# A change to a kernel

A Trainium2 kernel in raw Bass. Each change is traced through the code before it is run; then its result is given, and at the end why.

## The inputs

From the reference program:

~~~python
D_MODEL = 1024
BATCH = 1
SEQ = 1024
DEPTH = 1
DEC_BATCH = 8
DEC_SEQ = 8
PAST_LEN = 2048
PAGE_SIZE = 128
D_ATTN = D_MODEL // 2
D_CONV = D_MODEL - D_ATTN
HEAD_DIM = 64
N_HEADS = D_ATTN // HEAD_DIM
N_KV_HEADS = 2
KV_DIM = N_KV_HEADS * HEAD_DIM
WINDOW = 128
BLOCK = 128
CONV_WIDTH = 31
CONV_GROUPS = 8
MEM_LEN = 256
MEM_HEADS = 4
MEM_HEAD_DIM = D_MODEL // MEM_HEADS
N_GROUPS = 4
EXPERTS_PER_GROUP = 8
N_EXPERTS = N_GROUPS * EXPERTS_PER_GROUP
TOP_K = 2
D_EXPERT = D_MODEL // 4
D_IN = D_ATTN + 2 * KV_DIM + 2 * D_CONV
EPS = 1e-6
NEG_INF = -1e30
kernel_name = 'hymba_swa_conformer_hmoe_step'
~~~

The reference program's inputs, by name, type and shape:

~~~text
x_prompt: float32 [1, 1024, 1024]
x_sample: float32 [8, 8, 1024]
cache_swa_k: float32 [1, 8, 128, 2, 64]
cache_swa_v: float32 [1, 8, 128, 2, 64]
state_conv: float32 [1, 8, 30, 512]
cache_mem_k: float32 [1, 8, 256, 4, 256]
cache_mem_v: float32 [1, 8, 256, 4, 256]
mem_prompt: float32 [1, 256, 1024]
norm_mix_g: float32 [1, 1024]
w_in: float32 [1, 1024, 1792]
q_norm_g: float32 [1, 64]
k_norm_g: float32 [1, 64]
attn_sinks: float32 [1, 8]
conv_dw_w: float32 [1, 31, 512]
conv_dw_b: float32 [1, 512]
conv_ln_g: float32 [1, 512]
conv_ln_b: float32 [1, 512]
w_out: float32 [1, 1024, 1024]
norm_xa_g: float32 [1, 1024]
norm_mem_g: float32 [1, 1024]
w_mq: float32 [1, 1024, 1024]
w_mk: float32 [1, 1024, 1024]
w_mv: float32 [1, 1024, 1024]
mq_norm_g: float32 [1, 256]
mk_norm_g: float32 [1, 256]
w_mo: float32 [1, 1024, 1024]
norm_ffn_g: float32 [1, 1024]
w_router_group: float32 [1, 1024, 4]
b_router_group: float32 [1, 4]
w_router_expert: float32 [1, 1024, 32]
b_router_expert: float32 [1, 32]
w_exp_gate: float32 [1, 32, 1024, 256]
w_exp_up: float32 [1, 32, 1024, 256]
w_exp_down: float32 [1, 32, 256, 1024]
~~~

## The kernel

This version passes the check below. Parts that the changes do not touch are left out, as marked.

~~~python
import numpy as np
import concourse.bass as bass
from concourse import mybir
from contextlib import ExitStack
D = 1024
DC = D // 128
SEQ, DEC_B, DEC_T = 1024, 8, 8
NS = DEC_B * DEC_T
NTOK = SEQ + NS
HEADS, HD, KVH = 8, 64, 2
CONV, TAPS = 512, 31
CC = CONV // 128
# ... lines 13 to 15 left out
NG, EPG = 4, 8
NE, FE = 32, 256
# ... lines 18 to 23 stand in the diff
CONSTS = [("ident", 128), ("mean", 128), ("dist", 256), ("dist_s", 192), ("tri", 128), ("ones", 128),
          ("iota", 128), ("tri33", 33), ("tok", NT), ("thr", 8), ("o16", OVER)]
# ... lines 26 to 31 left out
def shape_constants():
    c = np.zeros((128, NCONST), np.float32)
    p = np.arange(128)
    def put(name, v):
        c[:v.shape[0], CAT[name][0]:CAT[name][1]] = v
# ... lines 37 to 44 left out
    put("dist_s", np.concatenate([np.where(dc < 128, dc, MASKED), np.where(same & (dn >= 0), dn, MASKED)], 1))
    put("tri", (p[:, None] < p[None, :]) * 1.0)
    put("ones", np.ones((128, 128)))
# ... lines 48 to 56 stand in the diff
    return c
def rows_of(s):
    return NS if s == 0 else 128
def build(nc, i, o):
    f32 = mybir.dt.float32
    i32 = mybir.dt.int32
# ... lines 63 to 66 left out
    with ctx:
        def sb(name, cols, dt=f32, rows=128):
            return ctx.enter_context(nc.sbuf_tensor(name, [rows, cols], dt))
        def sem(name):
            return ctx.enter_context(nc.semaphore(name))
        W = sb("W", 38912)
        RIN, ROUT, RMQ, RMO = 0, 14336, 22528, 30720
        G = sb("G", 12800)
# ... lines 75 to 79 left out
        sink8 = sb("sink8", 8)
        br_bc = sb("br_bc", 36)
        dwT = sb("dwT", CC * TAPS)
        LG = sb("LG", NT * 36)
# ... lines 84 to 90 stand in the diff
        st = sb("st", 96)
        def view(base, off, *dims):
            n = int(np.prod(dims))
            v = base[:, off:off + n]
            if len(dims) == 2:
                return v.rearrange("p (a b) -> p a b", a=dims[0])
            if len(dims) == 3:
                return v.rearrange("p (a b c) -> p a b c", a=dims[0], b=dims[1])
            if len(dims) == 4:
                return v.rearrange("p (a b c d) -> p a b c d", a=dims[0], b=dims[1], c=dims[2])
            return v
# ... lines 102 to 109 left out
        XR = [view(G, 4096 + 1024 * r, D) for r in range(4)]
# ... lines 111 to 119 left out
        S = view(W, RMO, HEADS, 256)
# ... lines 121 to 157 left out
        tri, ones, iota, tri33, tok, thr, o16 = (rc(n) for n in ("tri", "ones", "iota", "tri33", "tok", "thr", "o16"))
        _r = [512]
        def rt(*dims):
            v = view(G, _r[0], *dims)
            _r[0] += int(np.prod(dims))
            return v
        down8, R_M1, R_M2, RT9, R_T9, R_PG, R_E2 = rt(8), rt(NT), rt(NT), rt(NT), rt(NT), rt(NT), rt(NT)
        R_OG, R_K4, R_EG = rt(NT, NG), rt(NT, NG), rt(NT, NG)
        R_SEL, R_T8, R_K8, R_O1, R_O2 = (rt(NT, EPG) for _ in range(5))
        RO, RP3 = rt(2 * NT, NE), rt(2 * NT, NE)
        RM3, RA3 = rt(NT, NE), rt(NT, NE)
        RM, RA = RM3.rearrange("p t e -> p (t e)"), RA3.rearrange("p t e -> p (t e)")
# ... lines 170 to 176 stand in the diff
        ZG = [view(W, ROUT + 1024 * r, D) for r in range(2)]
        HG = [view(W, ROUT + 2048 + 1024 * r, DC, 128) for r in range(2)]
        YB = [view(W, ROUT + 4096 + 1024 * r, D) for r in range(2)]
# ... lines 180 to 193 stand in the diff
            return t[SEQ:NTOK, :] if s == 0 else t[(s - 1) * 128:s * 128, :]
        def x_rows(s):
# ... lines 196 to 198 left out
        def ring(name, n):
            return [sem(f"{name}{r}") for r in range(n)]
        M = {n: sem(n) for n in """c_in small_in wmk_in wmv_in win_in wout_in wmq_in wmo_in dist_in wr_in skv_in rconst_in
# ... lines 202 to 208 left out
            conv_tap halo ln1_done xc_ready ln_sq ln_diag ln3_done ln2_done lnr_ready ln_rs v_act ln_exp ct_ready wo_done x1_ready
            mkb_used mvb_used
# ... lines 211 to 217 stand in the diff
            "q2_ssq": ("qk_ssq", 2 + 2 * NT),
# ... lines 219 to 249 left out
            "r_ov": ("r_arg", 3),
# ... lines 251 to 266 stand in the diff
        for name, first in ALIAS.items():
            while first in ALIAS:
                first = ALIAS[first]
            M[name] = M[first]
# ... lines 271 to 277 stand in the diff
            return ap[:, None, :].to_broadcast([ap.shape[0], n, ap.shape[1]])
        def key_range(s):
            return (0, 192) if s == 0 else (128, 256) if s == 1 else (0, 256)
        def load_expert(eng, e, u, landed):
            if isinstance(e, int):
                g, up, dn = i["w_exp_gate"][0, e], i["w_exp_up"][0, e], i["w_exp_down"][0, e]
            else:
                g, up, dn = (i[n][0, bass.ds(e, 1)].rearrange("o a b -> (o a) b")
                             for n in ("w_exp_gate", "w_exp_up", "w_exp_down"))
            eng.dma_start(WGU[u][:, :, 0:FE], g.rearrange("(c p) n -> p c n", p=128)).then_inc(landed, 16)
            eng.dma_start(WGU[u][:, :, FE:2 * FE], up.rearrange("(c p) n -> p c n", p=128)).then_inc(landed, 16)
            eng.dma_start(WD[u], dn.rearrange("(c p) n -> p c n", p=128)).then_inc(landed, 16)
        def load_rows(eng, dst, src, landed):
# ... lines 291 to 300 stand in the diff
            kc = i["consts"]
# ... lines 302 to 312 left out
            for dst, name, n in ((GMK, "mk_norm_g", MHD), (gk_bc[:, :], "k_norm_g", HD), (sink_bc[:, :], "attn_sinks", HEADS),
                                 (br_bc[:, 0:NG], "b_router_group", NG), (br_bc[:, NG:36], "b_router_expert", NE)):
                sp.dma_start(dst, i[name].to_broadcast([128, n])).then_inc(M["small_in"], 16)
            mem = i["mem_prompt"][0]
            for m in range(2):
                sp.dma_start(XR[m], mem[m * 128:(m + 1) * 128, :]).then_inc(x_in[m], 16)
            load_rows(sp, w_mk, i["w_mk"][0], M["wmk_in"])
            load_rows(sp, w_mv, i["w_mv"][0], M["wmv_in"])
            for s in range(2):
                sp.dma_start(XR[s + 2][0:rows_of(s), :], x_rows(s)).then_inc(x_in[s + 2], 16)
# ... lines 323 to 331 left out
            sp.dma_start(DIST_S[0:NS, :], kc[0:NS, CAT["dist_s"][0]:CAT["dist_s"][1]]).then_inc(M["skv_in"], 16)
            sp.wait_ge(M["mv_done"], 4)
            wo = i["w_out"][0]
            for kv in range(2):
                sp.dma_start(w_out[64 * kv:64 * kv + 64, 0:4, :],
                             wo[256 * kv:256 * kv + 256, :].rearrange("(j p) n -> p j n", p=64)).then_inc(M["wout_in"], 16)
            sp.dma_start(w_out[:, 4:8, :], wo[512:1024, :].rearrange("(c p) n -> p c n", p=128)).then_inc(M["wout_in"], 16)
# ... lines 339 to 345 stand in the diff
            for it in range(NT + 2):
                s1, s3 = it, it - 2
                if s3 >= 0:
                    sp.wait_ge(M["x1_ready"], 2 * s3 + 2)
                    k = (s3 + 2) % 4
                    sp.dma_start(tok_rows(x1_d, s3), XR[k][0:rows_of(s3), :]).then_inc(x1_out[k], 16)
                if 2 <= it + 2 < NT:
# ... lines 353 to 357 left out
                    sp.dma_start(XR[k], x_rows(it + 2)).then_inc(x_in[k], 16)
# ... lines 359 to 383 left out
                if s3 == 6 or s3 == 7:
                    s = s3 - 6
                    sp.wait_ge(x1_out[s], 32)
                    sp.dma_start(XR[s][0:rows_of(s), :], tok_rows(x1_d, s)).then_inc(x1_in[s], 16)
# ... lines 388 to 393 left out
            for it in range(NT + 2):
                s1, s2, s3 = it, it - 1, it - 2
                if it == 0:
# ... lines 397 to 403 stand in the diff
                    if it + 2 == 3:
                        sp.wait_ge(x1_out[3], 32)
                    sp.dma_start(XR[k], tok_rows(x1_d, it + 2)).then_inc(x1_in[k], 16)
                if s2 == 0:
                    for b in range(2, DEC_B):
                        sp.wait_ge(M["mvb_used"], b - 1)
# ... lines 410 to 416 stand in the diff
                        load_expert(sp, e, e, wexp_in[e])
                if s1 == NT - 1:
                    sp.wait_ge(M["mq_done"], AFTER["mq_done"] + 2 * NT)
                    load_expert(sp, 2, 2, wexp_in[2])
            sp.wait_ge(M["mo_done"], AFTER["mo_done"] + 2 * NT)
            load_expert(sp, 3, 3, wexp_in[3])
# ... lines 423 to 461 stand in the diff
        @block.gpsimd
        def _(pool):
# ... lines 464 to 466 left out
            def rsqrt(src, dst, rs_sem, mul):
                pool.tensor_scalar(dst, src, mul, EPS, ALU.mult, ALU.add).then_inc(M["mean_eps"], 1)
# ... lines 469 to 471 left out
                pool.tensor_tensor(dst, dst, half, ALU.pow).then_inc(M[rs_sem], 1)
# ... lines 473 to 498 left out
            for it in range(NT + 2):
# ... lines 500 to 508 left out
                if s1 + 1 < NT:
# ... lines 510 to 553 stand in the diff
            pe.wait_ge(M["small_in"], 16 * 16)
# ... lines 555 to 875 left out
            def turn_rows(n, u, rows_in, count, banks=(0, 1)):
                pe.wait_ge(rows_in, count)
                for half in range(2):
                    for c in range(4):
                        k = 4 * half + c
                        mm = pe.transpose(B[half][:, c * 128:(c + 1) * 128], ZG[u][:, k * 128:(k + 1) * 128], ident)
                    yield mm
            def gate_up(u, par):
                for c in range(DC):
                    mm = pe.matmul(B[2 + par][:, :], HG[par][:, c, :], WGU[u][:, c, :], start=(c == 0), stop=(c == DC - 1))
                return mm
            def down(u, par):
                for half in range(2):
# ... lines 889 to 914 stand in the diff
                mm.then_inc(M["zt4_done"], 1)
            pe.wait_ge(M["hg_ready"], 2)
            pe.wait_ge(wexp_in[0], 48)
# ... lines 918 to 950 stand in the diff
            act.activation(cvec[:, 0:NV], B[6][:, 0:NV], ACT.Copy).then_inc(M["vec_ready"], 1)
            act.activation(view(dwT, 0, CC, TAPS), B[6][:, 64:192].rearrange("p (c t) -> p c t", c=CC)[:, :, 0:TAPS], ACT.Copy).then_inc(M["vec_ready"], 1)
# ... lines 953 to 974 left out
            for it in range(NT + 2):
                s1, s2, s3 = it, it - 1, it - 2
                if 0 <= s2 < NT:
# ... lines 978 to 981 left out
                    act.activation(QT[:, :, 0:n2], B[6][:, :].rearrange("p (j t) -> p j t", j=4)[:, :, 0:n2], ACT.Copy, scale=cvec[:, V_GQ:V_GQ + 1]).then_inc(M["qT_ready"], 1)
# ... lines 983 to 995 left out
                    act.activation(st[0:n2, 74:82], st[0:n2, 66:74], ACT.Exp).then_inc(M["s_exp"], 1)
                if 0 <= s3:
# ... lines 998 to 1002 left out
                    act.activation(TMP[:, 0:CC * n3], Y[s3].rearrange("p c t -> p (c t)"), ACT.Exp, scale=-1.0).then_inc(M["ln_exp"], 1)
                if s1 < NT:
# ... lines 1005 to 1010 left out
                    act.activation(U[0:n1, :], B[4][0:n1, :], ACT.Exp, scale=-1.0).then_inc(M["ub_exp"], 1)
# ... lines 1012 to 1059 left out
            for it in range(NT + 2):
                s1, s2, s3 = it, it - 1, it - 2
                if 0 <= s3:
                    n3 = rows_of(s3)
                    act.wait_ge(M["x2_ready"], AFTER["x2_ready"] + 2 * s3 + 2)
                    act.activation(SQ2[0:n3, :], XR[s3 % 4][0:n3, :], ACT.Square, accum_out=st[0:n3, 40:41]).then_inc(M["z3_sq"], 1)
# ... lines 1066 to 1096 left out
                if s1 + 1 < NT:
# ... lines 1098 to 1102 left out
                    act.activation(SQ3[0:rows_of(nxt), :], XR[nxt % 4][0:rows_of(nxt), :], ACT.Square,
                                   accum_out=st[0:rows_of(nxt), (nxt + NT + 2) % 2:(nxt + NT + 2) % 2 + 1]).then_inc(M["x_sq"], 1)
            act.wait_ge(M["r_arg"], 1)
# ... lines 1106 to 1136 stand in the diff
            steps = [0]
            def link(ins):
                steps[0] += 1
                ins.then_inc(M["dve"], 1)
                dve.wait_ge(M["dve"], steps[0])
# ... lines 1142 to 1159 left out
            for m in range(2):
# ... lines 1161 to 1167 left out
                dve.tensor_reduce(st[:, 4:8], Z.rearrange("p (h d) -> p h d", h=MH), X, ALU.add).then_inc(M["mk_ssq"], 1)
# ... lines 1169 to 1177 left out
                for half in range(2):
                    dve.tensor_tensor(MK_N[:, 2 * half:2 * half + 2, :], B[2 + half][:, :].rearrange("p (h d) -> p h d", h=2),
                                      bc(st[:, 8 + 2 * half:10 + 2 * half], MHD, 2), ALU.mult).then_inc(M["mk_normed"], 1)
                dve.wait_ge(M["mk_normed"], 2 * m + 2)
                dve.tensor_tensor(MK_N, MK_N, bc(GMK, MH, 1), ALU.mult).then_inc(M["mkn_ready"], 1)
                dve.wait_ge(M["mkt_done"], 2 * m + 2)
                dve.tensor_copy(MKT[:, 4:8, m * 128:(m + 1) * 128], B[7][:, :].rearrange("p (c t) -> p c t", c=4)).then_inc(M["mktD_ready"], 1)
            def conv_taps(s, k0, k1):
                n = rows_of(s)
                base = CC * TAPS * s
                for k in range(k0, k1):
# ... lines 1189 to 1196 left out
                    if tap == 0:
                        dve.tensor_scalar(y, src, w, cvec[:, V_DWB + c:V_DWB + c + 1], ALU.mult, ALU.add).then_inc(M["conv_tap"], 1)
                    else:
                        dve.wait_ge(M["conv_tap"], base + k - CC + 1)
# ... lines 1201 to 1339 left out
            for it in range(NT + 2):
# ... lines 1341 to 1366 left out
                if 0 <= s3:
# ... lines 1368 to 1372 left out
                    dve.tensor_scalar(Z3[0:n3, :], XR[s3 % 4][0:n3, :], st[0:n3, 41:42], None, ALU.mult).then_inc(M["z3_ready"], 1)
                if 0 <= s2 < NT:
# ... lines 1375 to 1386 left out
                    dve.tensor_tensor(S2[0:n2, :, :], S2[0:n2, :, :], bc(st[0:n2, 82:86], MEM, 2), ALU.mult).then_inc(M["p2_ready"], 1)
# ... lines 1388 to 1399 left out
                if 0 <= s3:
                    for half in range(2):
                        dve.wait_ge(M["z3t_done"], 2 * s3 + half + 1)
                        if s3:
                            dve.wait_ge(M["rt_done"], s3)
                        src = B[half][:, :].rearrange("p (c t) -> p c t", c=4)[:, :, 0:n3]
                        dve.tensor_tensor(H3[:, 4 * half:4 * half + 4, 0:n3], src, gain(V_FFN + 4 * half, 4, n3), ALU.mult).then_inc(M["h3_ready"], 1)
                    dve.wait_ge(M["rt_done"], s3 + 1)
                    if s3 == 0:
                        dve.wait_ge(M["moved_out"], 64)
                    dve.tensor_tensor(LG[0:n3, 36 * s3:36 * s3 + 36], B[2][0:n3, 0:36], br_bc[0:n3, :], ALU.add).then_inc(M["lg_ready"], 1)
                if s1 < NT:
                    dve.wait_ge(M["q2_sq"], AFTER["q2_sq"] + 2 * s1 + 2)
                    if s1:
                        dve.wait_ge(M["q2_rs"], AFTER["q2_rs"] + s1)
                    dve.tensor_reduce(st[0:n1, 32:36], Z[0:n1, :].rearrange("p (h d) -> p h d", h=MH), X, ALU.add).then_inc(M["q2_ssq"], 1)
# ... lines 1416 to 1421 left out
                    for half in range(2):
                        dve.tensor_tensor(QN2[0:n1, 2 * half:2 * half + 2, :], B[4 + half][0:n1, :].rearrange("p (h d) -> p h d", h=2),
                                          bc(st[0:n1, 36 + 2 * half:38 + 2 * half], MHD, 2), ALU.mult).then_inc(M["q2n_ready"], 1)
                if 0 <= s2 < NT:
                    xr = XR[s2 % 4]
                    for k, half in enumerate((1, 0)):
                        dve.wait_ge(M["mo_done"], AFTER["mo_done"] + 2 * s2 + k + 1)
                        cols = slice(512 * half, 512 * half + 512)
                        dve.tensor_tensor(xr[0:n2, cols], B[2 + half][0:n2, :], xr[0:n2, cols], ALU.add).then_inc(M["x2_ready"], 1)
# ... lines 1431 to 1442 left out
            dve.tensor_tensor(R_EG, lgG, bc(R_M1, NG, 2), ALU.subtract).then_inc(M["r_arg"], 1)
# ... lines 1444 to 1456 left out
            dve.tensor_tensor(R_E2, R_M2, R_M1, ALU.subtract).then_inc(M["r_arg"], 1)
# ... lines 1458 to 1462 left out
            for k, oh in enumerate((R_O1, R_O2)):
                for g in range(NG):
                    dst = RO[:, k * NT:(k + 1) * NT, g * EPG:(g + 1) * EPG]
# ... lines 1466 to 1472 left out
            dve.tensor_tensor(RTOT, RA3[:, NT - 1, :], RM3[:, NT - 1, :], ALU.add).then_inc(M["r_mask"], 1)
# ... lines 1474 to 1477 left out
            dve.tensor_copy(ROV[0:32, :], R_CNT[0:32, 0:1].to_broadcast([32, 128])).then_inc(M["r_ov"], 1)
# ... lines 1479 to 1492 left out
            link(dve.tensor_scalar(R_BASE, R_BASE, float(NE - 1), None, ALU.add))
            link(dve.tensor_tensor(R_BASE, R_BASE, R_EXP, ALU.subtract))
            link(dve.tensor_scalar(R_FL, R_FL, 1.0, None, ALU.min))
# ... lines 1496 to 1502 stand in the diff
            a.then_inc(M["r_rows"], 1)
            link(dve.tensor_tensor(RE3, bc(o16, NE, 2), bc(RBASE[:, 1:33], OVER, 1), ALU.is_ge))
            link(dve.tensor_reduce(R_EID, RE3, X, ALU.add))
            link(dve.tensor_scalar(R_EID, R_EID, float(NE - 1), None, ALU.min))
# ... lines 1507 to 1568 stand in the diff
        "norm_ffn_g", "w_router_group", "b_router_group", "w_router_expert", "b_router_expert",
        "w_exp_gate", "w_exp_up", "w_exp_down"]
_OUTS = [("y_p", (1, SEQ, D)), ("y_s", (DEC_B, DEC_T, D)), ("swa_k_p", (1, 1, 128, KVH, HD)), ("swa_v_p", (1, 1, 128, KVH, HD)),
# ... lines 1572 to 1585 left out
    for name, shape in _OUTS:
# ... lines 1587 to 1590 left out
~~~

## The check

Each version is built for the chip and then run in the instruction-level simulator with its race detector on. The run must end, and the outputs must be finite and agree with the reference within bounds. A version can fail by a data race, a semaphore race, a deadlock, NaN or inf, wrong values, a read of memory that it has not written, or a refusal by the build. The simulator fills memory that was never written with NaN and refuses most reads of bytes that still belong to an earlier tile.

## Change 1, to the kernel above

~~~diff
--- before.py
+++ after.py
@@ -18,6 +18,10 @@
 NT = 9
 OVER = 16
 NSLOT = NE + OVER
+NB = NE + 1
+PASSES, PER_PASS = 4, 8
+CRING = 6
+PAD_TOK, PAD_ROW = 4096.0, 60000.0
 EPS = 1e-6
 MASKED = 1e30
 SCALE, MSCALE = HD ** -0.5, MHD ** -0.5
@@ -48,9 +52,9 @@
     put("iota", np.tile(p[None, :], (128, 1)))
     put("tri33", (np.arange(32)[:, None] < np.arange(33)[None, :]) * 1.0)
     tok = np.zeros((128, NT))
-    tok[:NS, 0] = SEQ + t
+    tok[:NS, 0] = SEQ + t - PAD_TOK
     for s in range(1, NT):
-        tok[:, s] = (s - 1) * 128 + p
+        tok[:, s] = (s - 1) * 128 + p - PAD_TOK
     put("tok", tok)
     put("thr", np.tile(128.0 * np.arange(1, 9)[None, :], (128, 1)))
     put("o16", np.tile(np.arange(OVER)[None, :], (128, 1)))
@@ -84,7 +88,7 @@
         WR = sb("WR", DC * 36)
         gates = sb("gates", 2 * NT)
         idxs = sb("idxs", 4, i32)
-        slot_i = sb("slot_i", 2 * NT, i32)
+        rows_i = sb("rows_i", PASSES * 2 * NT, i32)
         idx_i = sb("idx_i", NSLOT, i32)
         eid_i = sb("eid_i", OVER + 1, i32)
         mhalf = sb("mhalf", 1)
@@ -170,7 +174,10 @@
         RTOT, R_CNT, R_GT, ROV, RBASE = rt(NE), rt(1), rt(8), rt(128), rt(33)
         R_RANK, R_EXP, R_BASE, R_FL, R_ROW = (rt(2 * NT) for _ in range(5))
         RG8, RE3, R_EID = rt(2 * NT, 8), rt(OVER, NE), rt(OVER)
+        R_GE, R_PM = rt(PASSES + 1, 2 * NT), rt(PASSES, 2 * NT)
+        assert _r[0] <= 4096
         RR, RQ = view(G, 9216, 2 * NT, 128), view(G, 11520, 2 * NT, NSLOT)
+        gm = dwT[:, 0:PASSES * 2 * NT]
         SLOT = [0, 6144, RMQ, RMO]
         WGU = [view(W, a, DC, 2 * FE) for a in SLOT]
         WD = [view(W, a + 4096, 2, D) for a in SLOT]
@@ -180,14 +187,13 @@
         EB = [view(W, ROUT + 6144 + 256 * r, FE) for r in range(2)]
         AB = [view(W, ROUT + 6656 + 256 * r, FE) for r in range(2)]
         AT = [view(W, ROUT + 7168 + 256 * r, 2, 128) for r in range(2)]
-        CX = [view(W, RIN + 1024 * r, D) for r in range(2)]
-        CY = [view(W, RIN + 2048 + 1024 * r, D) for r in range(4)]
-        CO = [view(W, RIN + 6144 + 1024 * r, D) for r in range(2)]
+        XS = [view(G, a, D) for a in (0, 1024, 2048, 3072, 8192)] + [XR[s % 4] for s in range(5, NT)]
+        CY = [view(W, a + 1024 * r, D) for a in (12288, 28672, 36864) for r in range(2)]
         B = [ctx.enter_context(nc.psum_tensor(f"bank{k}", [128, 512], f32)) for k in range(8)]
         x1_d = nc.dram_tensor("x1_scratch", [NTOK, D], f32).ap()
         x2_d = nc.dram_tensor("x2_scratch", [NTOK, D], f32).ap()
         z3_d = nc.dram_tensor("z3_scratch", [NTOK, D], f32).ap()
-        y_d = nc.dram_tensor("y_scratch", [NSLOT * 128, D], f32).ap()
+        y_d = [nc.dram_tensor(f"y_scratch{g}", [PER_PASS * 128 + (OVER * 128 if g == PASSES - 1 else 0), D], f32).ap() for g in range(PASSES)]
         xs_flat = i["x_sample"].rearrange("b t d -> (b t) d")
         xp_flat = i["x_prompt"].rearrange("b t d -> (b t) d")
         def tok_rows(t, s):
@@ -211,7 +217,7 @@
             z3_sq z3_rs z3_ready z3_out z3t_done h3_ready rt_done lg_ready
             r_arg r_exp ex_chain r_pref route_ready
             idx_copied gather_go zt4_done hg_ready gu_done gu_exp ab_ready at_done at_ready dn_done yb_readyA yb_readyD
-            co_ready co_done dve""".split()}
+            comb_ready cy_used xs_in y_done dve""".split()}
         AFTER, ALIAS = {}, {}
         for name, (first, count) in {
             "q2_sq": ("qk_sq", 4 + 2 * NT),
@@ -251,16 +257,15 @@
             "r_rows": ("r_arg", 4),
             "r_base": ("r_pref", 1),
             "r_table": ("r_pref", 2),
-            "over_t": ("zt4_done", 2 * NE),
-            "over_h": ("hg_ready", 2 * NE),
-            "over_gu": ("gu_done", NE),
-            "over_e": ("gu_exp", NE),
-            "over_at": ("at_done", NE),
-            "over_atr": ("at_ready", NE),
-            "over_dn": ("dn_done", 2 * NE),
-            "over_yA": ("yb_readyA", NE),
-            "over_yD": ("yb_readyD", NE),
-            "over_idx": ("idx_copied", NE // 4 - 1),
+            "over_t": ("zt4_done", 2 * NB),
+            "over_h": ("hg_ready", 2 * NB),
+            "over_gu": ("gu_done", NB),
+            "over_e": ("gu_exp", NB),
+            "over_at": ("at_done", NB),
+            "over_atr": ("at_ready", NB),
+            "over_dn": ("dn_done", 2 * NB),
+            "over_yA": ("yb_readyA", NB),
+            "over_yD": ("yb_readyD", NB),
         }.items():
             AFTER[name] = count
             ALIAS[name] = first
@@ -271,7 +276,10 @@
         x_in, x1_in, x1_out, x2_out = ring("x_in", 4), ring("x1_in", 4), ring("x1_out", 4), ring("x2_out", 4)
         mk_in, mv_in = ring("mkb_in", 2), ring("mvb_in", 2)
         wexp_in, zg_in, y_out = ring("wexp_in", 4), ring("zg_in", 2), ring("y_out", 2)
-        cx_in, cy_in, co_out = ring("cx_in", 2), ring("cy_in", 4), ring("co_out", 2)
+        cy_in = ring("cy_in", CRING)
+        def comb_at(n):
+            g, j = n // PER_PASS - 1, 3 * (n % PER_PASS - 2)
+            return [] if g < 0 or g >= PASSES - 1 or j < 0 else [2 * NT * g + j + c for c in range(3)]
         def bc(ap, n, axis):
             if axis == 2:
                 return ap[:, :, None].to_broadcast([ap.shape[0], ap.shape[1], n])
@@ -291,10 +299,6 @@
             rows = src.rearrange("(c p) n -> p c n", p=128)
             for c in range(0, DC, 2):
                 eng.dma_start(dst[:, c:c + 2, :], rows[:, c:c + 2, :]).then_inc(landed, 16)
-        def store_out(sp, s):
-            sp.wait_ge(M["co_ready"], s + 1)
-            dst = o["y_s"].rearrange("b t d -> (b t) d") if s == 0 else o["y_p"][0, (s - 1) * 128:s * 128, :]
-            sp.dma_start(dst, CO[s % 2][0:rows_of(s), :]).then_inc(co_out[s % 2], 16)
         block = ctx.enter_context(nc.Block())
         @block.sync
         def _(sp):
@@ -339,7 +343,7 @@
             sp.dma_start(DIST, kc[:, CAT["dist"][0]:CAT["dist"][1]]).then_inc(M["dist_in"], 16)
             sp.wait_ge(M["dve"], 1)
             zeros = LG[:, None, 0:256].to_broadcast([128, OVER * 4, 256])
-            sp.dma_start(y_d[NE * 128:, :].rearrange("(p n) (q d) -> p (n q) d", p=128, d=256), zeros).then_inc(M["moved_out"], 16)
+            sp.dma_start(y_d[PASSES - 1][PER_PASS * 128:, :].rearrange("(p n) (q d) -> p (n q) d", p=128, d=256), zeros).then_inc(M["moved_out"], 16)
             sp.dma_start(o["swa_k_s"][0, :, 0:128 - DEC_T], i["cache_swa_k"][0, :, DEC_T:128]).then_inc(M["moved_out"], 16)
             sp.dma_start(o["swa_v_s"][0, :, 0:128 - DEC_T], i["cache_swa_v"][0, :, DEC_T:128]).then_inc(M["moved_out"], 16)
             sp.dma_start(o["conv_s"][0, :, 0:PAST - DEC_T], i["state_conv"][0, :, DEC_T:PAST]).then_inc(M["moved_out"], 16)
@@ -397,7 +401,8 @@
                     sp.wait_ge(x1_out[2], 48)
                 if s3 >= 0:
                     sp.wait_ge(M["z3_ready"], s3 + 1)
-                    sp.wait_ge(x2_out[s3 % 4], 16 * (s3 // 4 + 1))
+                    if s3 <= 4:
+                        sp.wait_ge(x2_out[s3 % 4], 16 * (s3 // 4 + 1))
                     sp.dma_start(tok_rows(z3_d, s3), Z3[0:rows_of(s3), :]).then_inc(M["z3_out"], 16)
                 if 2 <= it + 2 < NT:
                     k = (it + 2) % 4
@@ -410,7 +415,8 @@
                         sp.dma_start(MVB[b % 2], i["cache_mem_v"][0, b].rearrange("(h p) e d -> p h (e d)", p=128)).then_inc(mv_in[b % 2], 16)
                 if 0 <= s2 < NT:
                     sp.wait_ge(M["x2_ready"], AFTER["x2_ready"] + 2 * s2 + 2)
-                    sp.dma_start(tok_rows(x2_d, s2), XR[s2 % 4][0:rows_of(s2), :]).then_inc(x2_out[s2 % 4], 16)
+                    if s2 <= 4:
+                        sp.dma_start(tok_rows(x2_d, s2), XR[s2 % 4][0:rows_of(s2), :]).then_inc(x2_out[s2 % 4], 16)
                 if s2 == 2:
                     sp.wait_ge(M["mvb_used"], DEC_B)
                     for e in range(2):
@@ -423,39 +429,34 @@
             r0 = CAT["tri"][0]
             sp.wait_ge(M["x2_ready"], AFTER["x2_ready"] + 2 * NT)
             sp.dma_start(RC, kc[:, r0:NCONST]).then_inc(M["rconst_in"], 16)
-            def store_y(n, u):
+            def store_y(n):
                 sp.wait_ge(M["yb_readyA"], n + 1)
                 sp.wait_ge(M["yb_readyD"], n + 1)
-                if isinstance(n, int):
-                    dst = y_d[n * 128:(n + 1) * 128, :]
-                else:
-                    dst = y_d[bass.ds(n * 128, 128), :]
-                sp.dma_start(dst, YB[u % 2]).then_inc(y_out[u % 2], 16)
-            with sp.Fori(0, NE // 4 - 1) as it:
-                for u in range(4):
-                    store_y(it * 4 + u, u)
-                    load_expert(sp, it * 4 + (u + 4), u, wexp_in[u])
-            for u in range(4):
-                store_y(NE - 4 + u, u)
-            sp.wait_ge(M["dn_done"], 2 * NE)
-            sp.wait_ge(M["moved_out"], 64)
+                g = min(n // PER_PASS, PASSES - 1)
+                sp.dma_start(y_d[g][(n - PER_PASS * g) * 128:(n - PER_PASS * g + 1) * 128, :], YB[n % 2]).then_inc(y_out[n % 2], 16)
+            sp.wait_ge(M["comb_ready"], 1)
+            for s in range(5):
+                sp.dma_start(XS[s][0:rows_of(s), :], tok_rows(x2_d, s)).then_inc(M["xs_in"], 16)
+            for n in range(NB):
+                store_y(n)
+                if n + 4 < NE:
+                    load_expert(sp, n + 4, n % 4, wexp_in[n % 4])
+                elif n + 4 == NE:
+                    first = sp.value_load(eid_i[0:1, 0:1], min_val=0, max_val=NE - 1)
+                    load_expert(sp, first, 0, wexp_in[0])
             total = sp.value_load(eid_i[0:1, OVER:OVER + 1], min_val=0, max_val=OVER)
-            with sp.Fori(0, OVER) as n:
+            with sp.Fori(1, OVER) as n:
                 with sp.If(total > n):
                     e = sp.value_load(eid_i[0:1, bass.ds(n, 1)], min_val=0, max_val=NE - 1)
                     load_expert(sp, e, 0, wexp_in[0])
-                    sp.wait_ge(M["over_yA"], AFTER["over_yA"] + n + 1)
-                    sp.wait_ge(M["over_yD"], AFTER["over_yD"] + n + 1)
-                    sp.dma_start(y_d[bass.ds(n * 128 + NE * 128, 128), :], YB[0]).then_inc(y_out[0], 16)
+                    sp.wait_ge(M["over_yA"], AFTER["over_yA"] + n)
+                    sp.wait_ge(M["over_yD"], AFTER["over_yD"] + n)
+                    sp.dma_start(y_d[PASSES - 1][bass.ds(n * 128 + PER_PASS * 128, 128), :], YB[0]).then_inc(y_out[0], 16)
             for s in range(NT):
-                if s >= 2:
-                    sp.wait_ge(M["co_ready"], s - 1)
-                sp.dma_start(CX[s % 2][0:rows_of(s), :], tok_rows(x2_d, s)).then_inc(cx_in[s % 2], 16)
-                if s >= 1:
-                    store_out(sp, s - 1)
-            store_out(sp, NT - 1)
-            sp.wait_ge(co_out[0], 16 * ((NT + 1) // 2))
-            sp.wait_ge(co_out[1], 16 * (NT // 2))
+                sp.wait_ge(M["cy_used"], 2 * NT * (PASSES - 1) + 2 * s + 2)
+                dst = o["y_s"].rearrange("b t d -> (b t) d") if s == 0 else o["y_p"][0, (s - 1) * 128:s * 128, :]
+                sp.dma_start(dst, XS[s][0:rows_of(s), :]).then_inc(M["y_done"], 16)
+            sp.wait_ge(M["y_done"], 16 * NT)
             sp.wait_ge(M["moved_out"], 64)
             sp.wait_ge(M["kvu_out"], 16 * (3 * DEC_B + 3))
             sp.wait_ge(M["mem_out"], 64)
@@ -510,44 +511,47 @@
                     norm_x(s1 + NT + 3, rows_of(s1 + 1))
             def gather(col, landed, buf):
                 pool.indirect_dma_start(out=buf, out_offset=None, in_=z3_d,
-                                        in_offset=bass.IndirectOffsetOnAxis(ap=col, axis=0)).then_inc(landed, 16)
+                                        in_offset=bass.IndirectOffsetOnAxis(ap=col, axis=0),
+                                        bounds_check=NTOK - 1, oob_is_err=False).then_inc(landed, 16)
+            def gather_y(q):
+                g, s, k = q // (2 * NT), q % (2 * NT) // 2, q % 2
+                at = 2 * NT * g + k * NT + s
+                if q >= CRING:
+                    pool.wait_ge(M["cy_used"], q - CRING + 1)
+                pool.indirect_dma_start(out=CY[q % CRING][0:rows_of(s), :], out_offset=None, in_=y_d[g],
+                                        in_offset=bass.IndirectOffsetOnAxis(ap=rows_i[0:rows_of(s), at:at + 1], axis=0),
+                                        bounds_check=y_d[g].shape[0] - 1, oob_is_err=False).then_inc(cy_in[q % CRING], 16)
             pool.wait_ge(M["route_ready"], 1)
             pool.wait_ge(M["z3_out"], 16 * NT)
             for n in range(2):
                 gather(idx_i[:, n:n + 1], zg_in[n], ZG[n])
-            with pool.Fori(0, NE // 4 - 1) as it:
-                pool.wait_ge(zg_in[0], it * 32 + 16)
-                pool.wait_ge(zg_in[1], it * 32 + 16)
-                pool.tensor_copy(idxs[:, :], idx_i[:, bass.ds(it * 4 + 2, 4)]).then_inc(M["idx_copied"], 1)
-                pool.wait_ge(M["idx_copied"], it + 1)
-                for u in range(4):
-                    pool.wait_ge(M["zt4_done"], it * 8 + (2 * u + 2))
-                    pool.sem_inc(M["gather_go"], 1)
-                    gather(idxs[:, u:u + 1], zg_in[u % 2], ZG[u % 2])
-            for n in range(NE - 2, NE):
-                pool.wait_ge(M["zt4_done"], 2 * (n - 1))
-                gather(idx_i[:, n:n + 1], zg_in[n % 2], ZG[n % 2])
-            pool.wait_ge(zg_in[0], 16 * NE // 2)
-            pool.wait_ge(zg_in[1], 16 * NE // 2)
-            pool.wait_ge(M["zt4_done"], 2 * NE)
+            for n in range(NB - 2):
+                pool.wait_ge(M["zt4_done"], 2 * n + 2)
+                gather(idx_i[:, n + 2:n + 3], zg_in[n % 2], ZG[n % 2])
+                for q in comb_at(n):
+                    if q % (2 * NT) == 0:
+                        g = q // (2 * NT)
+                        pool.wait_ge(M["comb_ready"], 1)
+                        for p in range(2):
+                            pool.wait_ge(y_out[p], 16 * (PER_PASS // 2) * (g + 1))
+                    gather_y(q)
+            for n in range(NB - 2, NE):
+                for q in comb_at(n):
+                    gather_y(q)
+            pool.wait_ge(zg_in[0], 16 * (NE // 2 + 1))
+            pool.wait_ge(M["zt4_done"], 2 * NB)
             total = pool.value_load(eid_i[0:1, OVER:OVER + 1], min_val=0, max_val=OVER)
-            with pool.Fori(0, OVER) as n:
+            with pool.Fori(1, OVER) as n:
                 with pool.If(total > n):
-                    pool.tensor_copy(idxs[:, 0:1], idx_i[:, bass.ds(n + NE, 1)]).then_inc(M["over_idx"], 1)
-                    pool.wait_ge(M["over_idx"], AFTER["over_idx"] + n + 1)
+                    pool.tensor_copy(idxs[:, 0:1], idx_i[:, bass.ds(n + NE, 1)]).then_inc(M["idx_copied"], 1)
+                    pool.wait_ge(M["idx_copied"], n)
                     pool.sem_inc(M["gather_go"], 1)
                     gather(idxs[:, 0:1], zg_in[0], ZG[0])
                     pool.wait_ge(y_out[0], n * 16 + (8 * NE + 16))
-            pool.wait_ge(y_out[0], 16 * NE // 2)
-            pool.wait_ge(y_out[1], 16 * NE // 2)
-            for s in range(NT):
-                if s >= 2:
-                    pool.wait_ge(M["co_ready"], s - 1)
-                for c in range(2):
-                    k = 2 * (s % 2) + c
-                    col = slot_i[0:rows_of(s), c * NT + s:c * NT + s + 1]
-                    pool.indirect_dma_start(out=CY[k][0:rows_of(s), :], out_offset=None, in_=y_d,
-                                            in_offset=bass.IndirectOffsetOnAxis(ap=col, axis=0)).then_inc(cy_in[k], 16)
+            pool.wait_ge(y_out[0], 16 * (NE // 2 + 1))
+            pool.wait_ge(y_out[1], 16 * (NE // 2))
+            for q in range(2 * NT * (PASSES - 1), 2 * NT * PASSES):
+                gather_y(q)
         @block.tensor
         def _(pe):
             pe.wait_ge(M["c_in"], 16)
@@ -889,26 +893,26 @@
                     for c in range(2):
                         mm = pe.matmul(B[6 + half][:, :], AT[par][:, c, :], WD[u][:, c, 512 * half:512 * half + 512], start=(c == 0), stop=(c == 1))
                     yield mm
-            def expert_step(n, u, more1, more2, first=False):
-                p = u % 2
-                if more1:
+            def expert_step(n):
+                p = n % 2
+                if n + 1 < NB:
                     pe.wait_ge(M["hg_ready"], n * 2 + 4)
-                    pe.wait_ge(wexp_in[(u + 1) % 4], ((n + 1) // 4 + 1) * 48 if isinstance(n, int) else (n - u + (4 if u == 3 else 0)) * 12 + 48)
-                    if not first:
+                    pe.wait_ge(wexp_in[(n + 1) % 4], ((n + 1) // 4 + 1) * 48)
+                    if n:
                         pe.wait_ge(M["ab_ready"], n)
-                    gate_up((u + 1) % 4, 1 - p).then_inc(M["gu_done"], 1)
-                if more2:
-                    for mm in turn_rows(n, p, zg_in[p], (n // 2 + 2) * 16 if isinstance(n, int) else (n - u) * 8 + (u // 2 + 2) * 16):
+                    gate_up((n + 1) % 4, 1 - p).then_inc(M["gu_done"], 1)
+                if n + 2 < NB:
+                    for mm in turn_rows(n, p, zg_in[p], (n // 2 + 2) * 16):
                         mm.then_inc(M["zt4_done"], 1)
                 pe.wait_ge(M["ab_ready"], n + 1)
                 for c in range(2):
                     mm = pe.transpose(B[4 + p][:, c * 128:(c + 1) * 128], AB[p][:, c * 128:(c + 1) * 128], ident)
                 mm.then_inc(M["at_done"], 1)
                 pe.wait_ge(M["at_ready"], n + 1)
-                if not first:
+                if n:
                     pe.wait_ge(M["yb_readyA"], n)
                     pe.wait_ge(M["yb_readyD"], n)
-                for mm in down(u, p):
+                for mm in down(n % 4, p):
                     mm.then_inc(M["dn_done"], 1)
             pe.wait_ge(M["route_ready"], 1)
             for mm in turn_rows(0, 0, zg_in[0], 16):
@@ -918,33 +922,27 @@
             gate_up(0, 0).then_inc(M["gu_done"], 1)
             for mm in turn_rows(1, 1, zg_in[1], 16):
                 mm.then_inc(M["zt4_done"], 1)
-            for u in range(4):
-                expert_step(u, u, True, True, first=(u == 0))
-            with pe.Fori(1, NE // 4 - 1) as it:
-                for u in range(4):
-                    expert_step(it * 4 + u, u, True, True)
-            for u in range(4):
-                n = NE - 4 + u
-                expert_step(n, u, n + 1 < NE, n + 2 < NE)
-            pe.wait_ge(M["yb_readyA"], NE)
-            pe.wait_ge(M["yb_readyD"], NE)
+            for n in range(NB):
+                expert_step(n)
+            pe.wait_ge(M["yb_readyA"], NB)
+            pe.wait_ge(M["yb_readyD"], NB)
             total = pe.value_load(eid_i[0:1, OVER:OVER + 1], min_val=0, max_val=OVER)
-            with pe.Fori(0, OVER) as n:
+            with pe.Fori(1, OVER) as n:
                 with pe.If(total > n):
                     for mm in turn_rows(0, 0, zg_in[0], n * 16 + (8 * NE + 16)):
                         mm.then_inc(M["over_t"], 1)
-                    pe.wait_ge(M["over_h"], AFTER["over_h"] + n * 2 + 2)
+                    pe.wait_ge(M["over_h"], AFTER["over_h"] + n * 2)
                     pe.wait_ge(wexp_in[0], n * 48 + (12 * NE + 48))
                     gate_up(0, 0).then_inc(M["over_gu"], 1)
-                    pe.wait_ge(M["ab_ready"], n + (NE + 1))
+                    pe.wait_ge(M["ab_ready"], n + NB)
                     for c in range(2):
                         mm = pe.transpose(B[4][:, c * 128:(c + 1) * 128], AB[0][:, c * 128:(c + 1) * 128], ident)
                     mm.then_inc(M["over_at"], 1)
-                    pe.wait_ge(M["over_atr"], AFTER["over_atr"] + n + 1)
+                    pe.wait_ge(M["over_atr"], AFTER["over_atr"] + n)
                     for mm in down(0, 0):
                         mm.then_inc(M["over_dn"], 1)
-                    pe.wait_ge(M["over_yA"], AFTER["over_yA"] + n + 1)
-                    pe.wait_ge(M["over_yD"], AFTER["over_yD"] + n + 1)
+                    pe.wait_ge(M["over_yA"], AFTER["over_yA"] + n)
+                    pe.wait_ge(M["over_yD"], AFTER["over_yD"] + n)
         @block.scalar
         def _(act):
             act.wait_ge(M["vec_tdone"], 1)
@@ -1106,31 +1104,27 @@
             act.activation(R_EG, R_EG, ACT.Exp).then_inc(M["r_exp"], 1)
             act.wait_ge(M["r_arg"], 2)
             act.activation(R_E2, R_E2, ACT.Exp).then_inc(M["r_exp"], 1)
-            def expert_step(n, u, first):
-                p = u % 2
+            def expert_step(n):
+                p = n % 2
                 act.wait_ge(M["gu_done"], n + 1)
-                act.activation(EB[p], B[2 + p][:, 0:FE], ACT.Exp, scale=-1.0).then_inc(M["gu_exp"], 1)
+                act.activation(EB[p], B[2 + p][:, 0:FE], ACT.Silu).then_inc(M["gu_exp"], 1)
                 act.wait_ge(M["at_done"], n + 1)
                 act.activation(AT[p], B[4 + p][:, 0:256].rearrange("p (c t) -> p c t", c=2), ACT.Copy).then_inc(M["at_ready"], 1)
-                if not first:
-                    act.wait_ge(y_out[p], (n // 2) * 16 if isinstance(n, int) else (n - u) * 8 + (u // 2) * 16)
+                if n >= 2:
+                    act.wait_ge(y_out[p], (n // 2) * 16)
                 act.wait_ge(M["dn_done"], n * 2 + 1)
                 act.activation(YB[p][:, 0:512], B[6][:, :], ACT.Copy).then_inc(M["yb_readyA"], 1)
-            for u in range(4):
-                expert_step(u, u, u < 2)
-            with act.Fori(1, NE // 4) as it:
-                for u in range(4):
-                    expert_step(it * 4 + u, u, False)
-            act.wait_ge(y_out[0], 16 * NE // 2)
+            for n in range(NB):
+                expert_step(n)
             total = act.value_load(eid_i[0:1, OVER:OVER + 1], min_val=0, max_val=OVER)
-            with act.Fori(0, OVER) as n:
+            with act.Fori(1, OVER) as n:
                 with act.If(total > n):
-                    act.wait_ge(M["over_gu"], AFTER["over_gu"] + n + 1)
-                    act.activation(EB[0], B[2][:, 0:FE], ACT.Exp, scale=-1.0).then_inc(M["over_e"], 1)
-                    act.wait_ge(M["over_at"], AFTER["over_at"] + n + 1)
+                    act.wait_ge(M["over_gu"], AFTER["over_gu"] + n)
+                    act.activation(EB[0], B[2][:, 0:FE], ACT.Silu).then_inc(M["over_e"], 1)
+                    act.wait_ge(M["over_at"], AFTER["over_at"] + n)
                     act.activation(AT[0], B[4][:, 0:256].rearrange("p (c t) -> p c t", c=2), ACT.Copy).then_inc(M["over_atr"], 1)
                     act.wait_ge(y_out[0], n * 16 + 8 * NE)
-                    act.wait_ge(M["over_dn"], AFTER["over_dn"] + n * 2 + 1)
+                    act.wait_ge(M["over_dn"], AFTER["over_dn"] + n * 2 - 1)
                     act.activation(YB[0][:, 0:512], B[6][:, :], ACT.Copy).then_inc(M["over_yA"], 1)
         @block.vector
         def _(dve):
@@ -1496,7 +1490,6 @@
             link(dve.tensor_tensor(R_BASE, R_BASE, R_FL, ALU.mult))
             link(dve.tensor_tensor(R_EXP, R_EXP, R_BASE, ALU.add))
             link(dve.scalar_tensor_tensor(R_RANK, R_EXP, 128.0, R_ROW, ALU.mult, ALU.add))
-            link(dve.tensor_copy(slot_i[:, :], R_RANK))
             for k in range(2 * NT):
                 dve.tensor_scalar(RR[:, k, :], iota, R_ROW[:, k:k + 1], None, ALU.is_equal)
                 a = dve.tensor_scalar(RQ[:, k, :], iota[:, 0:NSLOT], R_EXP[:, k:k + 1], tok[:, k % NT:k % NT + 1], ALU.is_equal, ALU.mult)
@@ -1507,62 +1500,65 @@
             link(dve.tensor_copy(eid_i[:, 0:OVER], R_EID))
             link(dve.tensor_copy(eid_i[:, OVER:OVER + 1], RBASE[:, 32:33]))
             dve.wait_ge(M["r_table"], AFTER["r_table"] + 1)
-            dve.tensor_copy(idx_i[:, :], B[2][:, 0:NSLOT]).then_inc(M["route_ready"], 1)
+            dve.tensor_scalar(idx_i[:, :], B[2][:, 0:NSLOT], PAD_TOK, None, ALU.add).then_inc(M["route_ready"], 1)
+            link(dve.memset(R_GE[:, 0, :], 1.0))
+            link(dve.memset(R_GE[:, PASSES, :], 0.0))
+            for g in range(1, PASSES):
+                link(dve.tensor_scalar(R_GE[:, g, :], R_RANK, float(PER_PASS * 128 * g), None, ALU.is_ge))
+            link(dve.tensor_tensor(R_PM, R_GE[:, 0:PASSES, :], R_GE[:, 1:PASSES + 1, :], ALU.subtract))
+            link(dve.tensor_tensor(view(gm, 0, PASSES, 2 * NT), R_PM, bc(gates[:, :], PASSES, 1), ALU.mult))
+            link(dve.tensor_scalar(R_RANK, R_RANK, -PAD_ROW, None, ALU.add))
+            link(dve.tensor_tensor(R_PM, R_PM, bc(R_RANK, PASSES, 1), ALU.mult))
+            for g in range(PASSES):
+                a = dve.tensor_scalar(view(rows_i, 0, PASSES, 2 * NT)[:, g, :], R_PM[:, g, :], PAD_ROW - PER_PASS * 128 * g, None, ALU.add)
+            a.then_inc(M["comb_ready"], 1)
             def take_rows(banks, buf, done, count, ready):
                 for half in range(2):
                     dve.wait_ge(done, count + half)
                     dve.tensor_tensor(buf[:, 4 * half:4 * half + 4, :], B[half][:, :].rearrange("p (c t) -> p c t", c=4), gain(V_FFN + 4 * half, 4), ALU.mult).then_inc(ready, 1)
-            def activate(p, e, a, sems, base):
-                dve.tensor_scalar(e, e, 1.0, None, ALU.add).then_inc(sems, 1)
-                dve.wait_ge(sems, base + 1)
-                dve.reciprocal(e, e).then_inc(sems, 1)
-                dve.wait_ge(sems, base + 2)
-                dve.tensor_tensor(e, B[2 + p][:, 0:FE], e, ALU.mult).then_inc(sems, 1)
-                dve.wait_ge(sems, base + 3)
+            def activate(p, e, a):
                 return dve.tensor_tensor(a, B[2 + p][:, FE:2 * FE], e, ALU.mult)
-            def expert_step(n, u, first, more1, more2):
-                p = u % 2
+            def combine(q):
+                g, s, k = q // (2 * NT), q % (2 * NT) // 2, q % 2
+                n = rows_of(s)
+                at = 2 * NT * g + k * NT + s
+                dve.wait_ge(cy_in[q % CRING], 16 * (q // CRING + 1))
+                if q:
+                    dve.wait_ge(M["cy_used"], q)
+                dve.scalar_tensor_tensor(XS[s][0:n, :], CY[q % CRING][0:n, :], gm[0:n, at:at + 1], XS[s][0:n, :],
+                                         ALU.mult, ALU.add).then_inc(M["cy_used"], 1)
+            def expert_step(n):
+                p = n % 2
                 dve.wait_ge(M["gu_exp"], n + 1)
-                if not first:
+                if n >= 2:
                     dve.wait_ge(M["at_done"], n - 1)
-                activate(p, EB[p], AB[p], M["ex_chain"], n * 3).then_inc(M["ab_ready"], 1)
-                if more2:
+                activate(p, EB[p], AB[p]).then_inc(M["ab_ready"], 1)
+                for q in comb_at(n):
+                    if q == 0:
+                        dve.wait_ge(M["comb_ready"], 1)
+                        dve.wait_ge(M["xs_in"], 80)
+                    combine(q)
+                if n + 2 < NB:
                     take_rows(None, HG[p], M["zt4_done"], n * 2 + 5, M["hg_ready"])
-                if not first:
-                    dve.wait_ge(y_out[p], (n // 2) * 16 if isinstance(n, int) else (n - u) * 8 + (u // 2) * 16)
+                if n >= 2:
+                    dve.wait_ge(y_out[p], (n // 2) * 16)
                 dve.wait_ge(M["dn_done"], n * 2 + 2)
                 dve.tensor_copy(YB[p][:, 512:1024], B[7][:, :]).then_inc(M["yb_readyD"], 1)
             take_rows(None, HG[0], M["zt4_done"], 1, M["hg_ready"])
             take_rows(None, HG[1], M["zt4_done"], 3, M["hg_ready"])
-            for u in range(4):
-                expert_step(u, u, u < 2, True, True)
-            with dve.Fori(1, NE // 4 - 1) as it:
-                for u in range(4):
-                    expert_step(it * 4 + u, u, False, True, True)
-            for u in range(4):
-                n = NE - 4 + u
-                expert_step(n, u, False, n + 1 < NE, n + 2 < NE)
-            dve.wait_ge(y_out[0], 16 * NE // 2)
+            for n in range(NB):
+                expert_step(n)
             total = dve.value_load(eid_i[0:1, OVER:OVER + 1], min_val=0, max_val=OVER)
-            with dve.Fori(0, OVER) as n:
+            with dve.Fori(1, OVER) as n:
                 with dve.If(total > n):
-                    take_rows(None, HG[0], M["over_t"], n * 2 + (2 * NE + 1), M["over_h"])
-                    dve.wait_ge(M["over_e"], AFTER["over_e"] + n + 1)
-                    activate(0, EB[0], AB[0], M["ex_chain"], n * 3 + 3 * NE).then_inc(M["ab_ready"], 1)
+                    take_rows(None, HG[0], M["over_t"], n * 2 + (2 * NB - 1), M["over_h"])
+                    dve.wait_ge(M["over_e"], AFTER["over_e"] + n)
+                    activate(0, EB[0], AB[0]).then_inc(M["ab_ready"], 1)
                     dve.wait_ge(y_out[0], n * 16 + 8 * NE)
-                    dve.wait_ge(M["over_dn"], AFTER["over_dn"] + n * 2 + 2)
+                    dve.wait_ge(M["over_dn"], AFTER["over_dn"] + n * 2)
                     dve.tensor_copy(YB[0][:, 512:1024], B[7][:, :]).then_inc(M["over_yD"], 1)
-            for s in range(NT):
-                n = rows_of(s)
-                k = s % 2
-                dve.wait_ge(cx_in[k], 16 * (s // 2 + 1))
-                dve.wait_ge(cy_in[2 * k], 16 * (s // 2 + 1))
-                if s >= 2:
-                    dve.wait_ge(co_out[k], 16 * (s // 2))
-                dve.scalar_tensor_tensor(CO[k][0:n, :], CY[2 * k][0:n, :], gates[0:n, s:s + 1], CX[k][0:n, :], ALU.mult, ALU.add).then_inc(M["co_done"], 1)
-                dve.wait_ge(M["co_done"], s + 1)
-                dve.wait_ge(cy_in[2 * k + 1], 16 * (s // 2 + 1))
-                dve.scalar_tensor_tensor(CO[k][0:n, :], CY[2 * k + 1][0:n, :], gates[0:n, NT + s:NT + s + 1], CO[k][0:n, :], ALU.mult, ALU.add).then_inc(M["co_ready"], 1)
+            for q in range(2 * NT * (PASSES - 1), 2 * NT * PASSES):
+                combine(q)
 _INS = ["x_prompt", "x_sample", "cache_swa_k", "cache_swa_v", "state_conv", "cache_mem_k", "cache_mem_v", "mem_prompt",
         "norm_mix_g", "w_in", "q_norm_g", "k_norm_g", "attn_sinks", "conv_dw_w", "conv_dw_b", "conv_ln_g", "conv_ln_b", "w_out",
         "norm_xa_g", "norm_mem_g", "w_mq", "w_mk", "w_mv", "mq_norm_g", "mk_norm_g", "w_mo",
~~~

### Trace

1. Hunks in order.
- Constants: `NB = 33`, `PASSES, PER_PASS = 4, 8`, `CRING = 6`, two pad values. `tok` entries become token minus 4096.
- `slot_i` becomes `rows_i`, 72 int columns.
- `R_GE`, `R_PM` join the `rt` scratch in `G`. `gm` aliases 72 columns of `dwT`.
- `CX/CY/CO` go. `XS` lies in `G`, and six `CY` buffers lie in `W`. `y_d` becomes four DRAM tensors.
- Semaphores: `comb_ready cy_used xs_in y_done` and ring `cy_in` of six arrive, and the `over_*` bases move to `NB`.
- SP: only tiles 0 to 4 of x2 are stored. There are 33 unrolled stores and loads, overflow starts at 1, and output is stored from `XS`.
- Pool: bounds-checked gathers, with `gather_y` interleaved by `comb_at`.
- PE, ACT and DVE: unrolled `expert_step`, `Silu`, and `combine` on DVE.

2. Scratch bounds. `rt` starts at 512. 62 → 574, 108 → 682, 360 → 1042, 1152 → 2194, 576 → 2770, 202 → 2972, 90 → 3062, 672 → 3734, then 90 + 72 → 3896. The assertion of 4096 holds. `RR` ends at 9216 + 2304 = 11520 and `RQ` at 12384, inside 12800.

3. SBUF total. Growth is 54 × 4 = 216 bytes. `W` and `G` take 206848, and the visible small tensors 32 + 144 + 496 + 1296 + 1152 + 72 + 16 + 288 + 192 + 68 + 4 + 384 = 4144, giving 210992 of about 212992. Lines 75 to 79 are left out, so the total cannot be formed. This stays a small open risk.

4. Index table. A filled slot gives (token − 4096) + 4096, and an empty one gives 4096, above `NTOK - 1` = 1087, so the gather skips the row. Sample partitions 64 to 127 have `tok` zero and add nothing. All values are integers below 2^24.

5. `rows_i`. With rank r in pass g, the result is r − 60000 + 60000 − 1024g = r − 1024g. In the other passes it is 60000 − 1024g, at least 56928, past bounds 1023 or 3071. For r = 6143 and g = 3 the row is 3071, the last of 3072. Each operation is `link`ed until the four final writes, which touch separate columns. The last increments `comb_ready`; VectorE is strict FIFO by the Trainium skill's TensorE page, so the three before it have finished.

6. Can a skipped row leave NaN in `CY` or `ZG`, since NaN times zero is NaN? `CY` lies at 12288–14336, 28672–30720 and 36864–38912. `w_in` covers 8 × 1792 = 14336 columns from 0, and the `RMQ` and `RMO` regions are 8192 columns each, exactly a 1024 × 1024 weight. `ZG` and `YB` lie in the region of `w_out`. All of these bytes held finite weights, and any later data there is likely finite too. Expert slots end at 6144, 12288, 28672 and 36864, so `CY` touches none. The stale finite value is multiplied by `gm` = 0.

7. `XS`. Tiles 5 to 8 stay in `XR[1], XR[2], XR[3], XR[0]`. The last x1 load is at it = 6, tile 8 into `XR[0]`, with s3 = 4. The guard `s3 <= 4` still waits `x2_out[0]` ≥ 32, so the x2 of tile 4 has left. Tiles 0 to 4 are reloaded after `comb_ready`, with their stores already waited on by SP. They overwrite routing scratch, whose last reader is the DVE operation that raises `comb_ready`. Whether another live buffer shares columns 8192–9216 is in lines left out. `combine(0)` waits `xs_in` 80 = 5 × 16.

8. Does `gm` destroy `dwT` too soon? The printed reader, `conv_taps`, is on the same DVE queue, long before, and the waits of `link` in between cover it.

9. y store and gather, pass 0. `comb_at(10)` = 0, 1, 2, then n = 15 gives 15, 16, 17. n = 18–23 and 26–31 serve passes 1 and 2, and n = 32 gives none, leaving 18 for the end. Pool waits `y_out[p]` ≥ 64, four stores per parity, n = 0 to 7. Could store 8 supply part of that count, as the Trainium skill's DMA page warns for two DMAs on one semaphore? Store 8 needs `yb_readyA` 9, and ACT raises that only after `y_out[0]` ≥ 64. One store per parity is in flight, so the count is exact.

10. `CY` ring. q = 6 waits `cy_used` ≥ 1, which is `combine(0)`. `cy_in[q % 6]` therefore has one DMA in flight. `combine(q)` waits 16 × (q // 6 + 1).

11. Is there a cycle? DVE step 12 needs q = 6 to 8. Pool trip 12 needs `zt4_done` ≥ 26, block 12, transposed in PE step 10, plus `cy_used` ≥ 3 from DVE step 10. DVE step 10 needs pool trip 10, which needs block 10 from PE step 8 and stores 0 to 7. PE step 10 needs `hg_ready` 24, blocks up to 11, taken by DVE step 9. Each dependency listed points to an earlier step, or to earlier work of the same step. At n = 31 the gathers need no further transpose. No cycle appears.

12. Block 32. SP at n = 28 loads `eid_i[0]` into slot 0. Nine loads make 432, and PE step 31 waits (32 // 4 + 1) × 48 = 432. `eid_i` precedes `comb_ready`, which SP has waited on. With no overflow its rows are all pads and are computed from finite stale data.
Its store goes to rows 1024–1151 of `y_d[3]`, over the zero fill. The removed SP wait on `moved_out` is covered, because DVE waits `moved_out` 64 at s3 = 0, long before `yb_readyD` 33.

13. Overflow trip n = 1. `zg_in[0]` 272 + 16 = 288, the 18th. `wexp_in[0]` 480, the tenth. `over_t` waits 67 and 68. `over_h` 68, `over_gu` 34, `over_dn` 67 and 68, `ab_ready` 34. ACT and DVE wait `y_out[0]` 272, store 32. Pool waits 288 afterwards, and `idx_copied` starts from zero and waits n. At n = 15 the store ends at row 1920 + 1024 + 128 = 3072. All agree.

14. Banks and pairs. `gate_up(n+1)` follows `ab_ready` n, so the readers of B[2+(1−p)] are finished. B[0], B[1] are refilled after `hg_ready` 2n + 4. `EB[p]` is rewritten after `gu_done` n + 1, itself after `ab_ready` n − 1. `AB[p]` waits `at_done` n − 1. For `AT[p]`, ACT waited on `dn_done` of block n − 1, past both halves of n − 2. In overflow, `at_done` 34 follows PE's wait for `yb_readyD` 33.

15. `ACT.Silu` equals gate times sigmoid, which the removed chain computed, and the following `tensor_tensor` has one PSUM input and one SBUF input, legal on VectorE. The Trainium skill's ScalarE page lists `Silu`. The two SBUF inputs of `combine` start at partition 0.

16. Last pass. Pool waits `y_out[0]` 272 and `y_out[1]` 256, all 33 stores, and the overflow stores were waited on inside the loop. SP waits `cy_used` 54 + 2s + 2, both choices of tile s, then stores; `y_done` 144 = 9 × 16.

17. Weighing. No printed count disagrees and no cycle or unordered pair was found. The riskiest new access is the `CY` gather that skips rows. Finite stale data in `W` and the zeros of `gm` close it, with `cy_used` guarding reuse. What stays open is SBUF space and unseen buffers around `XS[4]`. The forecast is a pass.

Verdict before the run: it passes the check (chance of passing: 77 in 100).

### Result

The version passed the check. It also gave the right result on a Trainium2 chip.

## Why change 1 passed

A near version failed with a data race:

~~~text
RaceCondition: Single-core race (core 0)
WRITE(G) without proper synchronization with prior op READ(G) which is DVE instruction #1907, but this WRITE is only synchronized with DVE instructions through #1902. The current op is SDMA packets on HWDGE queue of SP (qSPDynamicHW) engines 0,1,2,3,4,5,6,7,8,9,10,11,12,13,14,15 (#152 on engine 0).
[cut]
~~~

From that version to this one (the hunks that bear on the fault; 9 others are left out):

~~~diff
--- before.py
+++ after.py
@@ -430,6 +433,7 @@
                 sp.wait_ge(M["yb_readyA"], n + 1)
                 sp.wait_ge(M["yb_readyD"], n + 1)
-                sp.dma_start(y_d[n * 128:(n + 1) * 128, :], YB[n % 2]).then_inc(y_out[n % 2], 16)
-            sp.wait_ge(M["route_ready"], 1)
+                g = min(n // PER_PASS, PASSES - 1)
+                sp.dma_start(y_d[g][(n - PER_PASS * g) * 128:(n - PER_PASS * g + 1) * 128, :], YB[n % 2]).then_inc(y_out[n % 2], 16)
+            sp.wait_ge(M["comb_ready"], 1)
             for s in range(5):
                 sp.dma_start(XS[s][0:rows_of(s), :], tok_rows(x2_d, s)).then_inc(M["xs_in"], 16)
@@ -1503,5 +1510,7 @@
             link(dve.tensor_scalar(R_RANK, R_RANK, -PAD_ROW, None, ALU.add))
             link(dve.tensor_tensor(R_PM, R_PM, bc(R_RANK, PASSES, 1), ALU.mult))
-            dve.tensor_scalar(view(rows_i, 0, PASSES, 2 * NT), R_PM, PAD_ROW, None, ALU.add).then_inc(M["comb_ready"], 1)
+            for g in range(PASSES):
+                a = dve.tensor_scalar(view(rows_i, 0, PASSES, 2 * NT)[:, g, :], R_PM[:, g, :], PAD_ROW - PER_PASS * 128 * g, None, ALU.add)
+            a.then_inc(M["comb_ready"], 1)
             def take_rows(banks, buf, done, count, ready):
                 for half in range(2):
~~~

The riskiest new access is SP's reload of `XS[0]` to `XS[4]` into `G`. Slots 0 to 3 cover columns 0 to 4096, and the `rt` scratch fills 512 to 3896. `R_RANK` lies at 2972 to 2990, inside `XS[2]`. `R_GE` and `R_PM` lie at 3734 to 3896, inside `XS[3]`.

DVE still reads that scratch after `route_ready`: the `is_ge` loop, the subtraction, the gate product, the add on `R_RANK`, its product with `R_PM` and the final writes of `rows_i`. The line that keeps it right is `sp.wait_ge(M["comb_ready"], 1)`, since the last of those final writes raises `comb_ready`.

The near version has `sp.wait_ge(M["route_ready"], 1)` there. Its message fits: an SP-queue DMA's WRITE(G) is ordered only through DVE #1902, while #1907 still reads `G`. The message names no tile. Likely #1902 raises `route_ready`, and #1907, five later, is one of the `is_ge` reads of `R_RANK`: after the two memsets it is the first if the waits in `link` are numbered too, the third if they are not.

The deciding rule comes from the message: a write must be ordered after the engine's last read, not after an earlier increment of that engine. Before the change, `CX` loaded into `W`, so this overlap did not arise.

The trace in hindsight. The forecast was right. Step 7 decided it: it named the overwritten routing scratch and closed it with `comb_ready`, the wait that the near version lacked. Step 17 misjudged the risk: it called the `CY` gather the riskiest new access, while the near version raced at the `XS` reload. The counts recomputed agree: 3896 columns, 210992 bytes, 432 and 480 on `wexp_in[0]`, 272 and 288 on `y_out[0]`, row 3072, 144 on `y_done`.

Step 3's total, step 7's columns 8192 to 9216, step 6's finite stale data and step 8's only reader of `dwT` rested partly on left-out lines; the pass settles them for this run. Step 5's claim that the three earlier writes of `rows_i` have finished is inferred from queue order. The chip run gave the right result.

To carry over. When a DMA reuses scratch of a compute engine, list every later instruction that still reads or writes it and check that the awaited semaphore covers the last of them, not only an earlier result such as `route_ready`.
